# A change to a kernel

A Trainium2 kernel in Tile. Each change is traced through the code before it is run; then its result is given, and at the end why.

## The inputs

From the reference program:

~~~python
D_MODEL = 2048
BATCH = 1
SEQ = 256
DEPTH = 2
CTX_LEN = 256
GRID_W = 64
CHUNK = 128
EPS = 1e-6
A_HEADS = 4
A_DIM = 128
A_WIDTH = A_HEADS * A_DIM
B_HEADS = 8
B_KV_HEADS = 2
HEAD_DIM = 128
B_GROUP = B_HEADS // B_KV_HEADS
B_WIDTH = B_HEADS * HEAD_DIM
B_KV_WIDTH = B_KV_HEADS * HEAD_DIM
WINDOW = 128
ROPE_THETA = 10000.0
ROPE_FREQS = HEAD_DIM // 4
C_GROUPS = 4
C_DIM = 128
C_WIDTH = C_GROUPS * C_DIM
MIX_WIDTH = A_WIDTH + B_WIDTH + C_WIDTH
SPLIT_SIZES = (A_WIDTH, A_WIDTH, A_WIDTH, B_WIDTH, B_KV_WIDTH, B_KV_WIDTH, B_WIDTH, C_WIDTH, C_WIDTH)
IN_COLS = 3 * A_WIDTH + 2 * B_WIDTH + 2 * B_KV_WIDTH + 2 * C_WIDTH
NEG_INF = -1e30
kernel_name = "hybrid_gmlp_swa_fnet_diffusion_trunk"
_drawn_inputs = setup_inputs
def setup_inputs(seed: int = 0) -> dict:
    key = jax.random.key(seed)
    ks = jax.random.split(key, 20)
    nrm = jax.random.normal
    f32 = jnp.float32
    return {
        "x": nrm(ks[0], (BATCH, SEQ, D_MODEL), f32),
        "c": nrm(ks[1], (BATCH, D_MODEL), f32),
        "ctx": nrm(ks[2], (BATCH, CTX_LEN, D_MODEL), f32),
        "c_ctx": nrm(ks[3], (D_MODEL,), f32),
        "w_mod": nrm(ks[4], (DEPTH, D_MODEL, 3 * D_MODEL), f32) * D_MODEL ** -0.5,
        "b_mod": nrm(ks[5], (DEPTH, 3 * D_MODEL), f32) * 0.01,
        "g_pre": 1.0 + 0.01 * nrm(ks[6], (DEPTH, D_MODEL), f32),
        "g_post": 1.0 + 0.01 * nrm(ks[7], (DEPTH, D_MODEL), f32),
        "w_in": nrm(ks[8], (DEPTH, D_MODEL, IN_COLS), f32) * D_MODEL ** -0.5,
        "w_out": nrm(ks[9], (DEPTH, MIX_WIDTH, D_MODEL), f32) * MIX_WIDTH ** -0.5,
        "g_sgu": 1.0 + 0.01 * nrm(ks[10], (DEPTH, A_WIDTH), f32),
        "w_sgu": nrm(ks[11], (DEPTH, A_HEADS, CHUNK, CHUNK), f32) * CHUNK ** -0.5,
        "b_sgu": nrm(ks[12], (DEPTH, A_HEADS, CHUNK), f32) * 0.01,
        "sink": nrm(ks[13], (DEPTH, B_HEADS), f32) * 0.5,
        "w_fourier": nrm(ks[14], (DEPTH, C_GROUPS, C_DIM, C_DIM), f32) * C_DIM ** -0.5,
        "b_fourier": nrm(ks[15], (DEPTH, C_GROUPS, C_DIM), f32) * 0.01,
    }
def setup_inputs(seed=0):
    import zlib
    import numpy as np
    out = dict(_drawn_inputs(seed))
    spreads = {}
    factors = {'b_mod': 3.051,
     'g_pre': 5.301,
     'g_post': 7.411,
     'g_sgu': 8.0,
     'b_sgu': 8.0,
     'sink': 8.0,
     'b_fourier': 8.0}
    for name, (base, spread) in spreads.items():
        noise = np.random.default_rng([zlib.crc32(name.encode()), seed]).standard_normal(out[name].shape)
        drawn = base * np.exp(spread * noise) if base else spread * noise
        out[name] = __import__('jax').numpy.asarray(drawn.astype(out[name].dtype))
    for name, factor in factors.items():
        out[name] = (out[name] * factor).astype(out[name].dtype)
    return out
~~~

## The kernel

This version passes the check below. Parts that the changes do not touch are left out, as marked.

~~~python
from contextlib import ExitStack
import concourse.bass as bass
import concourse.tile as tile
from concourse import mybir
from concourse._compat import with_exitstack
F32 = mybir.dt.float32
F32R = mybir.dt.float32r
BF16 = mybir.dt.bfloat16
AF = mybir.ActivationFunctionType
ALU = mybir.AluOpType
P = 128
D = 2048
KT = D // P
S = 256
T = 2 * S
EPS = 1e-6
SCALE = 128 ** -0.5
NEG = -1e30
ORDER = [0, 1, 2, 3, 12, 13, 14, 15, 4, 5, 6, 7, 8, 9, 10, 11]
PAIRS, ALONE = [0], list(range(KT))
COL = dict(au=0, av=512, ag=1024, q=1536, k=2560, v=2816, bg=3072, cx=4096, cg=4608)
def units():
    u = []
    u += [("av", COL["av"], 512, 4 * i, 4) for i in range(4)]
    u += [("au01", COL["au"], 256, 8 * i, 8) for i in range(2)]
    u += [(f"au{h}", COL["au"] + 128 * h, 128, 0, 16) for h in (2, 3)]
    u += [(f"cx{h}", COL["cx"] + 128 * h, 128, 0, 16) for h in range(4)]
    u += [(f"ag{h}", COL["ag"] + 128 * h, 128, 0, 16) for h in range(4)]
# ... lines 29 to 34 left out
UNITS = units()
UIDX = {}
for _i, _u in enumerate(UNITS):
    UIDX.setdefault(_u[0], []).append(_i)
CONST = [("ident", 128), ("sel", 2), ("selq", 32), ("cos", 256), ("sin", 256), ("cc", 128), ("sc", 128),
# ... lines 40 to 44 left out
NCONST = _o
NFIRST = 162
NKEEP = COFF["m0"][0]
VEC = [("bmod", 48), ("gpre", 16), ("gpost", 16), ("gsgu", 4), ("bf", 4)]
# ... lines 49 to 52 left out
NVEC = _o
@with_exitstack
def trunk_kernel(ctx: ExitStack, tc: tile.TileContext, xT, xhalf, cT, wss, wsl, wmod, win, wout0, wout1, const, vec, rows,
                 wmat, bs, sink, out):
    nc = tc.nc
    V, A, G, PE, DMA = nc.vector, nc.scalar, nc.gpsimd, nc.tensor, nc.sync
    pool = ctx.enter_context(tc.tile_pool(name="sb", bufs=1))
    psum = ctx.enter_context(tc.tile_pool(name="ps", bufs=1, space=bass.MemoryType.PSUM))
    W2K = 7
    cnt = [0]
    def sb(shape, dt, tag, bufs=1):
        cnt[0] += 1
        return pool.tile(shape, dt, tag=tag, bufs=bufs, name=f"{tag}_{cnt[0]}")
    def w2k(shape, dt=F32):
        return sb(shape, dt, "w2k", W2K)
    def mm_ps(name="mm"):
        cnt[0] += 1
        return psum.tile([P, 512], F32, tag="mm", bufs=6, name=f"ps_{name}_{cnt[0]}")
    def ms_ps(name="ms"):
        cnt[0] += 1
        return psum.tile([P, 512], F32, tag="ms", bufs=2, name=f"ps_{name}_{cnt[0]}")
# ... lines 74 to 87 left out
        def __init__(self, n):
            self.n = n
        def __enter__(self):
            self.p = tc.cur_priority
            tc.cur_priority = self.p + self.n
        def __exit__(self, *a):
            tc.cur_priority = self.p
    def cc(name):
        o, w = COFF[name]
        return cst[:, o - P:o - P + w]
    def vc(l, name):
        o, w = VOFF[name]
        return vecs[:, l, o:o + w]
# ... lines 101 to 106 left out
    def mod_cols(l, cb, ps8):
        what, j0 = cb // 4, (cb % 4) * 4
        b = vc(l, "bmod")[:, cb * 4:cb * 4 + 4].unsqueeze(2).to_broadcast([P, 4, 2])
        sl = slice(j0, j0 + 4)
        if what == 0:
            V.tensor_tensor(out=sh[l][:, sl], in0=ps8, in1=b, op=ALU.add)
        else:
            dst = (gs[l] if what == 1 else gg0)[:, sl]
            g = vc(l, "gpre" if what == 1 else "gpost")[:, sl].unsqueeze(2).to_broadcast([P, 4, 2])
            V.scalar_tensor_tensor(out=dst, in0=ps8, scalar=1.0 if what == 1 else 0.0, in1=b,
                                   op0=ALU.add, op1=ALU.add)
            V.tensor_tensor(out=dst, in0=dst, in1=g, op=ALU.mult)
    def mod_start(k0, nk):
        ps = ms_ps("mod")
        n = 2 * P * nk
        for kg in range(4):
            src = wss[PAIRS.index(k0), kg] if nk == 2 else wsl[ALONE.index(k0), kg]
            if nk == 1:
                odd = ("hh14 hl14", "hh15 hl15") if k0 < 8 else ("yo0 yo1", "yo2 yo3")
                tags = (("mraw", "mraw", "macc", "vv"), ("mg", "mgl") + odd)[k0 % 2][kg]
            else:
                tags = " ".join(f"{t}{8 + 2 * kg + i}" for i in range(2) for t in ("hh", "hl"))
            tags = tags.split()
            ws, step = [], 4 // len(tags)
            for kk, tag in zip(range(0, 4, step), tags):
                w = sb([P, step, n], F32, tag, 2 if tag == "mraw" else 1)
                DMA.dma_start(w, src[:, kk:kk + step])
                ws += [w[:, i] for i in range(step)]
            for kk in range(4):
                PE.matmul(ps[32 * kk:32 * kk + 32, 0:n], cpad[:, kg * 4 + kk], ws[kk], start=kg == 0,
                          stop=kg == 3, tile_position=(0, 32 * kk))
            if kg < 3:
                yield
        r = w2k([P, n])
        V.transpose(r, ps[:, 0:n])
        yield
        ps = ms_ps("modc")
        rv = r.rearrange("p (j q c) -> p j q c", q=4, c=32)
        for q in range(4):
            PE.matmul(ps[32 * q:32 * q + 32, 0:4 * nk], cc("selq"), rv[:, :, q, 0:2], start=True, stop=True,
                      tile_position=(0, 32 * q))
        v = ps[:, 0:4 * nk].rearrange("p (j s) -> p j s", s=2)
        sl = slice(k0, k0 + nk)
        bm = vc(0, "bmod")
        def wide(c):
            return c.unsqueeze(2).to_broadcast([P, nk, 2])
        V.scalar_tensor_tensor(out=gs[0][:, sl], in0=v[:, 0:nk], scalar=1.0, in1=wide(bm[:, 16 + k0:16 + k0 + nk]),
                               op0=ALU.add, op1=ALU.add)
        V.tensor_tensor(out=gs[0][:, sl], in0=gs[0][:, sl], in1=wide(vc(0, "gpre")[:, sl]), op=ALU.mult)
        V.tensor_tensor(out=sh[0][:, sl], in0=v[:, nk:2 * nk], in1=wide(bm[:, sl]), op=ALU.add)
    def mod_dve(l, cb, red):
        acc = sb([P, 2, 512], F32, "macc")
        for kg in range(4):
            for kk in range(4):
                if kk % 2 == 0:
                    w = sb([P, 2, 512], F32, "mraw", 2)
                    DMA.dma_start(w, wmod[(cb - 8) if l == 0 else 4 + cb, kg][:, kk:kk + 2])
                for s in range(2):
                    c = cs[:, kg * 4 + kk, s:s + 1]
                    if kg == 0 and kk == 0:
                        V.tensor_scalar(out=acc[:, s], in0=w[:, kk % 2], scalar1=c, scalar2=None, op0=ALU.mult)
                    else:
                        V.scalar_tensor_tensor(out=acc[:, s], in0=w[:, kk % 2], scalar=c, in1=acc[:, s],
                                               op0=ALU.mult, op1=ALU.add)
                if kk % 2 and (kg < 3 or kk < 3):
                    yield
        t = sb([P, 2, 512], F32, "mraw", 2)
        for s in range(2):
            V.transpose(t[:, s], acc[:, s])
            V.tensor_reduce(out=red[:, s], in_=t[:, s].rearrange("p (b j) -> p b j", j=32),
                            axis=mybir.AxisListType.X, op=ALU.add)
        yield
    def mod_four(l, cbs):
        red = sb([P, 4, 2, 16], F32, "red", 2)
        for i, cb in enumerate(cbs):
            yield from mod_dve(l, cb, red[:, i])
        later.add(mod_end(l, cbs, red), 45.0)
    def mod_end(l, cbs, red):
        ps = ms_ps("modc")
        for q in range(4):
            PE.matmul(ps[32 * q:32 * q + 32, 0:32], cc("selq"),
                      red.rearrange("p c s (j q) -> p c s j q", q=4)[:, :, :, :, q], start=True, stop=True,
                      tile_position=(0, 32 * q))
        for i, cb in enumerate(cbs):
            mod_cols(l, cb, ps[:, 8 * i:8 * i + 8].rearrange("p (s j) -> p j s", s=2))
        yield 0.0
    def mod_gate1():
        for c, tag in enumerate(("ctrh", "ctrl", "nstrh", "nstrl")):
            acc = sb([P, 512], F32, tag)
            for kk in range(KT):
                if kk % 2 == 0:
                    w = sb([P, 2, 512], F32, "mraw", 2)
                    DMA.dma_start(w, wmod[12 + c, kk // 4][:, kk % 4:kk % 4 + 2])
                if kk == 0:
                    V.tensor_scalar(out=acc, in0=w[:, 0], scalar1=cs[:, 0, 0:1], scalar2=None, op0=ALU.mult)
                else:
                    V.scalar_tensor_tensor(out=acc, in0=w[:, kk % 2], scalar=cs[:, kk, 0:1], in1=acc,
                                           op0=ALU.mult, op1=ALU.add)
                if kk % 2 and kk < KT - 1:
                    yield
            g1.append(acc)
            yield
    def gate1(c):
        r = [sb([P, 512], F32, tag) for tag in ("ws", "bsb")]
        for i in range(2):
            DMA.dma_start(r[i], rows[None, i, c * 512:(c + 1) * 512].to_broadcast([P, 512]))
        ps = ms_ps("gate")
        PE.matmul(ps, ones, g1[c], start=True, stop=True)
        V.tensor_tensor(out=g1[c], in0=r[0], in1=ps, op=ALU.add)
        V.tensor_tensor(out=g1[c], in0=g1[c], in1=r[1], op=ALU.mult)
    def mod_rest():
        yield from mod_four(0, range(8, 12))
        yield from mod_four(1, range(4, 8))
        yield from mod_four(1, range(0, 4))
        while "acc" not in state:
            yield
        yield from mod_gate1()
    state = {"ctx": [], "phase": "", "owed": 0.0}
    mods = mod_rest()
    LAG = 400
    YF = [5.0, 2.8], [6.0, 5.2]
    RATE = dict(au0=2, cx0=2.2, ag0=2.2, cg0=2.2, k0=2, v0=2, q0=1.8, bg0=2.2, out0=2.8,
                k1=2.5, v1=2.5, q1=1, bg1=0.3, out1=1.4)
    NEAR = [0] * 14 + [1, 2, 3]
    LOADS = [1, 1, 1, 2, 1, 1, 1, 1, 1, 0, 2, 0, 1, 1, 1, 0]
    SPLITS = [1, 1, 1, 2, 0, 1, 0, 2, 1, 1, 0, 2, 0, 1, 1, 1]
    MIDDLE, NEXT = 3, 5
    LOWC = 60
    YT = 3.0
    GATES = {4: 0}, {0: 1}, {0: 2, 14: 3}, {}
    YH = 2.0
    NX, LATE = 4, 6
    YX, YR, YC, YE = 1.0, 0.8, 1.5, 5.0
    YQ, YA, YB = [5.5, 6.0], [10.0, 8.0], [3.8, 4.0]
    def pace():
        state["owed"] += RATE.get(state["phase"], 0.0) / 2
        while state["owed"] >= 1:
            state["owed"] -= 1
            with low(LAG), tc.issue_after(W.last.ins):
                next(mods, None)
    class Later:
        def __init__(self):
            self.now, self.tasks = 0.0, []
        def add(self, gen, delay=0.0):
            self.tasks.append([self.now + delay, gen])
        def step(self, t):
            d = next(t[1], None)
            if d is None:
                self.tasks.remove(t)
            else:
                t[0] = max(t[0], self.now) + d
        def tick(self, dt):
            self.now += dt
            for t in list(self.tasks):
                if t[0] <= self.now:
                    self.step(t)
        def flush(self):
            while self.tasks:
                self.step(min(self.tasks, key=lambda t: t[0]))
    later = Later()
    HELD = 3
    NHI, NLO, NRAW = 4, 4, 3
    TAIL = [(("mraw", 2), ("mraw", 2)), (("macc", 1), ("ws bsb", 1)),
            (("yo8 yo9", 1), ("yo10 yo11", 1)), (("yo12 yo13", 1), ("yo14 yo15", 1))]
    AU2 = [(("hh12 hl12", 1), ("hh13 hl13", 1)), (("yo4 yo5", 1), ("yo6 yo7", 1))]
    BACK = 8
    class Stream:
        AHEAD = 3
        def __init__(self):
            self.src, self.out, self.pos, self.stop = [], [], 0, 0
            self.raws = []
            self.place, self.behind = {}, {}
            for l in range(2):
                def half(name, i, h):
                    return win[l, UIDX[name][i], h]
                for i in range(2):
                    a = [half("av", 2 * i, 0), half("au01", i, 0), half("av", 2 * i, 1),
                         half("av", 2 * i + 1, 0), half("au01", i, 1), half("av", 2 * i + 1, 1)]
                    if l == 0:
                        a.insert(3 - i, half("au2", 0, i))
                        self.place[len(self.src) + 3 - i] = AU2[i]
                    self.src += a
                for i, u in enumerate(UNITS):
                    if u[0] not in ("av", "au01") + ("au2",) * (l == 0):
                        self.src += [win[l, i, 0], win[l, i, 1]]
                if l == 0:
                    self.src += [wout0[j, i] for j in range(KT) for i in range(2)]
                else:
                    self.src += [wout1[c, i] for c in range(4) for i in range(8)]
                if l == 0:
                    n = len(self.src) - 2 * HELD
                    self.place[n] = (("mraw", 2), ("mraw", 2))
                    self.place[n + 1] = (("macc", 1), ("mg", 1))
            for i, tags in enumerate(TAIL):
                self.place[len(self.src) - len(TAIL) + i] = tags
        def load(self):
            r = sb([P, 1024], F32, "raw", NRAW)
            DMA.dma_start(r, self.src[len(self.raws)])
            self.raws.append(r)
        def emitting(self, cut=1024):
            if len(self.raws) == len(self.out):
                self.load()
            n = len(self.out)
            r = self.raws[n]
            tags = self.place.get(n, (("whi", NHI), ("wlo", NLO)))
            hi, lo = ([sb([P, 1024 // len(t[0].split())], F32R, tag, t[1]) for tag in t[0].split()] for t in tags)
            self.out.append((hi, lo))
            cut = min(cut, 1024 // max(len(hi), len(lo)))
            for i in range(0, 1024, cut):
                c = slice(i, i + cut)
                ph, pl = part((hi, lo), c)
                with ExitStack() as after:
                    for i in self.behind.get(n, ()):
                        after.enter_context(tc.issue_after(i.ins))
                    A.copy(ph, r[:, c])
                yield
                self.last = V.tensor_tensor(out=pl, in0=r[:, c], in1=ph.bitcast(F32), op=ALU.subtract)
                yield
        def emit(self):
            for _ in self.emitting():
                pass
        def fetch(self):
            while len(self.out) < min(self.pos + 1 + (NEAR[self.pos] if self.pos < len(NEAR) else self.AHEAD), self.stop or len(self.src)):
                self.emit()
        def next(self):
            self.fetch()
            pace()
            self.pos += 1
            return self.out[self.pos - 1]
    W = Stream()
    def mm3(ps, st, mv, start, stop):
        PE.matmul(ps, st[0], mv[0], start=start, stop=False)
        PE.matmul(ps, st[0], mv[1], start=False, stop=False)
        PE.matmul(ps, st[1], mv[0], start=False, stop=stop)
    def part(w, c):
        def of(t):
            if not isinstance(t, list):
                return t[:, c]
            n = t[0].shape[-1]
            return t[c.start // n][:, c.start % n:c.start % n + c.stop - c.start]
        return of(w[0]), of(w[1])
    split = {}
    def split_into(hi, lo, src):
        A.copy(hi, src)
        V.tensor_tensor(out=lo, in0=src, in1=hi.bitcast(F32), op=ALU.subtract)
        return hi, lo
    def split_of(src, tag):
        n = src.shape[-1]
        return split_into(sb([P, n], F32R, tag + "h"), sb([P, n], F32R, tag + "l"), src)
    def rstd_cols(sums, n, dim):
        t = sb([P, 4], F32, "rs_a", 2)
        V.tensor_scalar(out=t[:, :n], in0=sums, scalar1=1.0 / dim, scalar2=EPS, op0=ALU.mult, op1=ALU.add)
        r = sb([P, 4], F32, "rs_b", 2)
        G.tensor_tensor(out=r[:, :n], in0=t[:, :n], in1=mhalf[:, :n], op=ALU.pow)
        return r
    def col_sums(ps, q, n, start=True, stop=True):
        if start:
            PE.matmul(ps[:, 0:n], ones, zero4[:, 0:n], start=True, stop=False)
        for j in range(n):
            PE.matmul(ps[:, j:j + 1], q[:, j * P:(j + 1) * P], ones[:, 0:1], start=False, stop=stop and j == n - 1)
    wz = sb([P, T], BF16, "join", 2)
    def warm(ps, n):
        for _ in range(n):
            PE.matmul(ps, wz[:, 0:P], wz, start=True, stop=True)
    def bcast(r, n):
        ps = ms_ps("rb")
        for j in range(n):
            PE.matmul(ps[:, j * P:(j + 1) * P], r[:, j:j + 1].to_broadcast([P, P]), ident, start=True, stop=True)
        return ps
    hh = [None] * KT
    hl = [None] * KT
    def new_h(k):
        hh[k] = sb([P, T], F32R, f"hh{k}")
        hl[k] = sb([P, T], F32R, f"hl{k}")
    def h_of(l, k, sl):
        if l == 0:
            return hh[k][:, sl], hl[k][:, sl]
        s, a = sl.start // S, sl.start % S
        t, b = (hh, hl)[s][k], a + sl.stop - sl.start
        return t[:, a:b], t[:, S + a:S + b]
# ... lines 387 to 393 left out
            V.scalar_tensor_tensor(out=t[:, sl], in0=yo[k][:, sl], scalar=gs[l][:, k, s:s + 1],
                                   in1=rb[:, rsl], op0=ALU.mult, op1=ALU.mult)
        for s in streams:
            sl = slice(s * S, (s + 1) * S)
            first = A.activation(h_of(l, k, sl)[0], t[:, sl], AF.Identity, bias=sh[l][:, k, s:s + 1])
        next(iter(between), None)
        for s in streams:
            sl = slice(s * S, (s + 1) * S)
            hi, lo = h_of(l, k, sl)
            last = V.scalar_tensor_tensor(out=lo, in0=t[:, sl], scalar=sh[l][:, k, s:s + 1],
                                          in1=hi.bitcast(F32), op0=ALU.add, op1=ALU.subtract)
        return first, last
    def add_sq(acc, src, sl, first):
        if first:
            A.activation(acc[:, sl], src, AF.Square)
        else:
            q = w2k([P, T])
            A.activation(q[:, sl], src, AF.Square)
            V.tensor_tensor(out=acc[:, sl], in0=acc[:, sl], in1=q[:, sl], op=ALU.add)
    FULL, LAT, CTX = slice(0, T), slice(0, S), slice(S, T)
    PASS = 0.648 / T
    def tunit(n, sl=None):
        sl = slice(0, n) if sl is None else sl
        ps = mm_ps("t")
        for k in range(KT):
            if k % 8 == 0:
                w = W.next()
            c = slice((k % 8) * P, (k % 8 + 1) * P)
            mm3(ps[:, sl], part(w, c), (hh[k][:, sl], hl[k][:, sl]), k == 0, k == KT - 1)
            later.tick(PASS * n)
        return ps
    def mm2(ps, w, h, k):
        PE.matmul(ps, w[0], h, start=k == 0, stop=False)
        PE.matmul(ps[:, 0:S], w[1], h[:, 0:S], start=False, stop=k == KT - 1)
    def joined(ps):
        t = sb([P, S], F32, "join", 2)
        A.copy(t, ps[:, S:T])
        V.tensor_tensor(out=t, in0=t, in1=ps[:, 0:S], op=ALU.add)
        return t
    def tunit1(streams):
        pss = [mm_ps("t") for _ in streams]
        for k in range(KT):
            if k % 8 == 0:
                w = W.next()
            for s, ps in zip(streams, pss):
                mm2(ps, part(w, slice((k % 8) * P, (k % 8 + 1) * P)), (hh, hl)[s][k], k)
                later.tick(PASS * S)
        return [joined(ps) for ps in pss]
    def hold_unit(ws, sl):
        ps = mm_ps("t")
        for k in range(KT):
            c = slice((k % 8) * P, (k % 8 + 1) * P)
            mm3(ps[:, sl], part(ws[k // 8], c), (hh[k][:, sl], hl[k][:, sl]), k == 0, k == KT - 1)
            later.tick(PASS * (sl.stop - sl.start))
        return ps
    blocks = [(k, 2) for k in range(0, 8, 2)] + [(k, 1) for k in range(8, KT)]
    def layer(l):
        last = l == 1
        n = S if last else T
        nt = n // P
        ysl = (lambda k: y1[k] if k < 4 else yo[k][:, S:T]) if last else (lambda k: yo[k])
        y1 = {}
        if last:
            a = sb([P, 4, 256], F32, "macc")
            c = [sb([P, 2, S], F32, f"kt{j}") for j in range(2)]
            for j in range(4):
                y1[j], y1[12 + j] = a[:, j], c[j // 2][:, j % 2]
        ytmp = (lambda k: y1.get(k)) if last else ysl
        av = [mm_ps("av") for _ in range(nt)]
        au = [mm_ps("au") for _ in range(2)] + [ms_ps("au") for _ in range(1 - l)]
        ws_ = {}
        def take(k, which=(0,)):
            for i in which:
                if k % (2, 4, 8)[i] == 0:
                    ws_[i] = W.next()
        def start_av(k, ts):
            avw = ws_[0]
            c = slice((k % 2) * 512, (k % 2 + 1) * 512)
            for t in ts:
                sl = slice(t * P, (t + 1) * P)
                mm3(av[t], h_of(l, k, sl), part(avw, c), k == 0, k == KT - 1)
        def start_au(k, heads=(0, 1, 2)):
            for j in heads[:3 - l]:
                if j == 2:
                    c, auw = slice((k % 8) * P, (k % 8 + 1) * P), ws_[2]
                else:
                    c, auw = slice((k % 4) * 256 + j * P, (k % 4) * 256 + (j + 1) * P), ws_[1]
                if last:
                    mm2(au[j], part(auw, c), hh[k], k)
                else:
                    mm3(au[j], part(auw, c), (hh[k], hl[k]), k == 0, k == KT - 1)
            later.tick(PASS * 512 * nt + PASS * n * 2)
        if l == 0:
            for k in range(KT):
                m = mod_start(k + 1, 1) if k + 1 < KT else iter([None] * 4)
                def mods_next():
                    for _ in range(4):
                        next(m)
                    for _ in range(LOADS[k]):
                        W.load()
                def h_next():
                    todo = SPLITS[k]
                    if k + 1 < KT:
                        list(m)
                        e = W.emitting(512) if todo else iter(())
                        next(e, None)
                        make_h(0, k + 1, rb0, [0, 1], e)
                        list(e)
                        todo -= todo > 0
                    for _ in range(todo):
                        W.emit()
                if k % 2 == 0:
                    take(k)
                if k >= NEXT:
                    mods_next()
                    start_av(k, range(nt))
                    if k == KT - 2:
                        first_stage.close()
                    h_next()
                    if k >= KT - 2:
                        for _ in range(2):
                            with low(LAG), tc.issue_after(W.last.ins):
                                next(mods)
                    take(k, (1, 2))
                    start_au(k)
                elif k == 0:
                    start_av(0, range(nt))
                    mods_next()
                    warm(au[2], 3)
                    h_next()
                    warm(au[2], 6)
                    take(0, (1,))
                    start_au(0, (0, 1))
                elif k < MIDDLE:
                    start_av(k, range(nt))
                    take(k, (1,))
                    start_au(k, (0,))
                    mods_next()
                    start_au(k, (1,))
                    h_next()
                    if k == 2:
                        ws_[2] = W.next()
                        for i in range(k + 1):
                            start_au(i, (2,))
                else:
                    start_av(k, range(nt // 2))
                    mods_next()
                    start_av(k, range(nt // 2, nt))
                    h_next()
                    take(k, (1,))
                    start_au(k)
        for i, (k0, nk) in enumerate(blocks if l else ()):
            for k in range(k0, k0 + nk):
                made = make_h(1, k, rbs[0], [0])
            if i == 0:
                W.behind = {len(W.out): made, len(W.out) + 1: made}
                with tc.issue_after(made[0].ins), tc.issue_after(made[1].ins):
                    state["late"]()
            take(k0, (0, 1))
            start_av(k0, range(nt))
            if nk == 2:
                start_au(k0)
                start_av(k0 + 1, range(nt))
            start_au(k0 + nk - 1)
        if l == 0:
            for k in range(KT):
                yo[k] = sb([P, T], F32, f"yo{k}")
            DMA.dma_start(cst[:, NFIRST - P:], const[:, NFIRST:NKEEP])
            with low(LOWC):
                for name in ("m0", "ct", "nst"):
                    o, w = COFF[name]
                    raw = w2k([P, w])
                    DMA.dma_start(raw, const[:, o:o + w])
                    if w == P:
                        split[name] = sb([P, P], F32R, f"{name}r")
                        A.copy(split[name], raw)
                    else:
                        split[name] = split_of(raw, f"{name}r")
        ws = sb([P, 4, P], F32, "ws")
        DMA.dma_start(ws, wmat[l, 0])
        wf = w2k([P, 4, P])
        DMA.dma_start(wf, wmat[l, 1])
        bsb = sb([P, 4, P], F32, "bsb")
        DMA.dma_start(bsb, bs[l][None].to_broadcast([P, 4, P]))
        skb = sb([P, 8], F32, "skb")
        DMA.dma_start(skb, sink[l][None].to_broadcast([P, 8]))
        nskb = sb([P, 8], F32, "nskb")
        V.tensor_scalar(out=nskb, in0=skb, scalar1=-1.0, scalar2=None, op0=ALU.mult)
        def branch_a():
            vt = [w2k([P, 512]) for _ in range(nt)]
            ss = sb([P, 4], F32, "ss")
            for j in range(len(au)):
                A.activation(ytmp(j), joined(au[j]) if last else au[j], AF.Gelu_apprx_tanh)
            for t in range(nt):
                A.activation(vt[t], av[t], AF.Gelu_apprx_tanh)
            for t in range(nt):
                A.activation(av[t], vt[t], AF.Square, accum_out=ss[:, t:t + 1])
            r = rstd_cols(ss[:, 0:nt], nt, 512)
            for t in range(nt):
                V.tensor_scalar(out=vt[t], in0=vt[t], scalar1=r[:, t:t + 1], scalar2=None, op0=ALU.mult)
            yield 11.0 if l == 0 else 7.0
            for h in range(4):
                ps = ms_ps("mix")
                for t in range(nt):
                    PE.matmul(ps[:, t * P:(t + 1) * P], vt[t][:, h * P:(h + 1) * P], ws[:, h], start=True, stop=True)
                m = w2k([P, nt, P])
                V.scalar_tensor_tensor(out=m, in0=ps[:, 0:n].rearrange("p (t q) -> p t q", q=P),
                                       scalar=vc(l, "gsgu")[:, h:h + 1],
                                       in1=bsb[:, h].unsqueeze(1).to_broadcast([P, nt, P]),
                                       op0=ALU.mult, op1=ALU.add)
                V.tensor_tensor(out=ytmp(h), in0=ytmp(h), in1=m.rearrange("p t q -> p (t q)"), op=ALU.mult)
                yield (4.0 if h == 1 else 2.0) if l == 0 else (7.0 if h == 1 else 2.0)
        mg = sb([P, 4, 2, P], F32R, "mg"), sb([P, 4, 2, P], F32R, "mgl")
        def fourier_mats():
            for j, nm in enumerate(("cc", "sc")):
                ps = ms_ps("mg")
                PE.matmul(ps, cc(nm), wf.rearrange("p g d -> p (g d)"), start=True, stop=True)
                split_into(mg[0][:, :, j], mg[1][:, :, j], ps.rearrange("p (g d) -> p g d", d=P))
            yield 0.0
        def fourier(g, ps):
            e = w2k([P, n // S, 2, P])
            p2 = ps[:, 0:n].rearrange("p (s t) -> p s t", t=S)
            A.copy(e[:, :, :, 0:1], ps[:, 0:n].rearrange("p (s j t) -> p s j t", j=2, t=P)[:, :, :, 0:1])
            back = w2k([P, n // S, P])
            A.copy(back, p2[:, :, P:S])
            for j, op in enumerate((ALU.add, ALU.subtract)):
                V.tensor_tensor(out=e[:, :, j, 1:P], in0=p2[:, :, 1:P], in1=back[:, :, P - 1:0:-1], op=op)
            x = split_into(w2k([P, n], F32R), w2k([P, n], F32R), e.rearrange("p s j t -> p (s j t)"))
            yield YF[l][0]
            z = mm_ps("z")
            mgg = [m[:, g].rearrange("p a b -> p (a b)") for m in mg]
            for s in range(n // S):
                a = ms_ps("f1")
                for j in range(2):
                    t = 2 * s + j
                    mm3(a[:, j * 256:(j + 1) * 256], part(x, slice(t * P, (t + 1) * P)), mgg, True, True)
                a1 = w2k([P, 2, P], F32R), w2k([P, 2, P], F32R)
                split_into(*a1, a.rearrange("p (q d) -> p q d", d=P)[:, 0::3])
                split_into(a1[0][0:1, 1], a1[1][0:1, 1], a[0:1, 256:384])
                yield YF[l][1]
                zs = z[:, s * S:(s + 1) * S]
                for j, nm in enumerate(("ct", "nst")):
                    mm3(zs, [m[:, j] for m in a1], split[nm], j == 0, j == 1)
            A.activation(ytmp(12 + g), z[:, 0:n], AF.Identity, bias=vc(l, "bf")[:, g:g + 1])
        def rope(hi, lo, ps, ctx=None):
# ... lines 639 to 654 left out
        def attention(h, ps):
# ... lines 656 to 660 left out
            for b in range(2):
                s = mm_ps("sc")
                mm3(s, part(q, slice(b * P, (b + 1) * P)), kt[g], True, False)
                mask = (identr, split["m0"]) if b == 0 else (split["m0"], identr)
                PE.matmul(s[:, (1 - b) * P:(2 - b) * P], *mask, start=False, stop=True)
                sc.append((s, T))
                V.tensor_reduce(out=mx[:, b:b + 1], in_=s, axis=mybir.AxisListType.X, op=ALU.max)
            if not last:
                s = mm_ps("scc")
                for b in range(2):
                    mm3(s[:, b * S:(b + 1) * S], part(q, slice(S + b * P, S + (b + 1) * P)),
                        part(kt[g], CTX), True, True)
                sc.append((s, S))
                V.tensor_reduce(out=mx[:, 2:4], in_=s.rearrange("p (b k) -> p b k", k=S),
                                axis=mybir.AxisListType.X, op=ALU.max)
            nm = sb([P, 4], F32, "nm", 2)
            V.tensor_scalar(out=nm[:, :nt], in0=mx[:, :nt], scalar1=-SCALE, scalar2=nskb[:, h:h + 1],
                            op0=ALU.mult, op1=ALU.min)
            es = sb([P, 4], F32, "es", 2)
            A.activation(es[:, :nt], nm[:, :nt], AF.Exp, bias=skb[:, h:h + 1])
            den = sb([P, 4], F32, "den", 2)
            prob = []
            for i, (s, w) in enumerate(sc):
# ... lines 684 to 688 left out
                prob.append(p)
            V.tensor_tensor(out=den[:, :nt], in0=den[:, :nt], in1=es[:, :nt], op=ALU.add)
            V.reciprocal(den[:, :nt], den[:, :nt])
            for i, (s, w) in enumerate(sc):
                for b in range(T // w):
# ... lines 694 to 698 left out
            def pv(half):
                for j in range(2):
                    kk = 2 * half + j
                    dst, kv = (o[:, LAT], kk) if half < 2 else (o[:, CTX], 2 + j)
                    mm3(dst, part(vv, slice(kv * 256 + g * P, kv * 256 + (g + 1) * P)),
                        part(pts[half], slice(j * S, (j + 1) * S)), kk in (0, 4), kk in (3, 5))
# ... lines 705 to 721 left out
        def gate(k, ps):
            assert not last or k < 4 or k in state["ctx"]
            th = w2k([P, n])
            A.activation(th, ps[:, 0:n], AF.Tanh, scale=0.5)
            V.scalar_tensor_tensor(out=th, in0=th, scalar=1.0, in1=ps[:, 0:n], op0=ALU.add, op1=ALU.mult)
            V.scalar_tensor_tensor(out=ysl(k), in0=th, scalar=0.5, in1=ysl(k) if 4 <= k < 12 else ytmp(k), op0=ALU.mult, op1=ALU.mult)
        later.add(branch_a())
        later.add(fourier_mats(), 3.0)
        later.tick(0.0)
        state["phase"] = f"au{l}"
        for h in range(len(au), 4):
            ps = tunit1([0])[0] if last else tunit(n)
            A.activation(ytmp(h), ps[:, 0:n], AF.Gelu_apprx_tanh)
# ... lines 735 to 786 left out
    def o_evac(j, ps, o, acc, streams, first):
        for s in streams:
            sl = slice(s * S, (s + 1) * S)
            A.activation(o[:, sl], ps[:, sl], AF.Copy, scale=gg0[:, j, s:s + 1])
        sl = slice(streams[0] * S, (streams[-1] + 1) * S)
        add_sq(acc, ps[:, sl], sl, first)
    def out_proj():
# ... lines 794 to 799 left out
        held = []
        W.stop = len(W.src) // 2
        state["phase"] = ""
        for j in range(KT - HELD, KT):
            held.append([W.next(), W.next()])
            ps = hold_unit(held[-1], LAT)
            yo[j] = sb([P, T], F32, f"yo{j}")
            o_evac(j, ps, yo[j], acc, [0], False)
        later.add(boundary(acc), 1.0)
        for j in range(KT - HELD, KT):
            ps = hold_unit(held[j - KT + HELD], CTX)
            if j < KT - 1:
                with low(200):
                    o_evac(j, ps, yo[j], acc, [1], False)
        state["late"] = lambda: o_evac(KT - 1, ps, yo[KT - 1], acc, [1], False)
        W.stop = 0
        later.flush()
# ... lines 817 to 819 left out
        def turn():
            for j, tag in enumerate(("vv", "mg", "mgl", "kt0 kt1")):
                tag = tag.split()
                tl = [sb([P, 2 // len(tag), 512], F32, t) for t in tag]
                for t in range(2):
                    x1[j, t] = tl[0][:, t] if len(tl) == 1 else tl[t][:, 0]
                    ps = ms_ps("x1")
                    for i in range(4):
                        PE.transpose(ps[:, i * P:(i + 1) * P], yo[4 * j + i][:, t * P:(t + 1) * P], ident)
                    A.copy(x1[j, t], ps)
                    yield YT
# ... lines 831 to 835 left out
        def products(c, k, t, ps):
            ts = slice(t * P, (t + 1) * P)
            mm3(ps, (hh[k][:, ts], hl[k][:, ts]), part(w[k // 2], slice((k % 2) * 512, (k % 2 + 1) * 512)),
                k == 0, k == KT - 1)
        def evac(c, t, ps):
            gy[c, t] = sb([P, 512], F32, f"yo{2 * c + t}")
            A.activation(w2k([P, 512]), ps, AF.Square, accum_out=sums[:, t, c:c + 1])
            if c < 3:
                V.tensor_tensor(out=gy[c, t], in0=ps, in1=g1[c], op=ALU.mult)
            if c == 2:
                V.tensor_reduce(out=tot[:, t:t + 1], in_=sums[:, t, 0:3], axis=mybir.AxisListType.X, op=ALU.add)
                V.tensor_scalar(out=tot[:, t:t + 1], in0=tot[:, t:t + 1], scalar1=1.0 / D, scalar2=EPS,
                                op0=ALU.mult, op1=ALU.add)
# ... lines 849 to 884 left out
    def rms_of(s, acc, wait):
        ps = ms_ps("rs")
        col_sums(ps, acc, 2)
        r = rstd_cols(ps[:, 0:2], 2, D)
        yield wait
        return bcast(r, 2)[:, 0:S]
    def boundary(acc):
        x0s = []
        def load():
            x0s.append(sb([P, 4, S], F32, "raw", NRAW))
            DMA.dma_start(x0s[-1], xhalf[0, len(x0s) - 1])
        for _ in range(2):
            load()
        r0 = yield from rms_of(0, acc[:, LAT], 2.2)
        cs_ps = mm_ps("rs2")
        pend = []
        for k in range(KT):
            if k in (4, 8):
                load()
            V.tensor_tensor(out=yo[k][:, LAT], in0=yo[k][:, LAT], in1=r0, op=ALU.mult)
            (G if k % 2 else V).tensor_tensor(out=yo[k][:, LAT], in0=yo[k][:, LAT], in1=x0s[k // 4][:, k % 4],
                                              op=ALU.add)
            q = w2k([P, S])
            A.activation(q, yo[k][:, LAT], AF.Square)
            pend.append(q)
            if k % NX == NX - 1:
                yield YX
                for i, q in enumerate(pend):
                    kk = k + 1 - len(pend) + i
                    c = slice(32 * (kk % 4), 32 * (kk % 4) + 32)
                    PE.matmul(cs_ps[c, 0:S], ones[:, 0:32], q, start=kk < 4, stop=kk >= KT - 4,
                              tile_position=(0, 32 * (kk % 4)))
                pend = []
        row = w2k([P, S])
        V.tensor_copy(row, cs_ps[:, 0:S])
        yield YR
        ps = ms_ps("rs")
        for j in range(2):
            PE.matmul(ps[:, j:j + 1], row[:, j * P:(j + 1) * P], cc("sel")[:, 0:1], start=True, stop=True)
        r = rstd_cols(ps[:, 0:2], 2, D)
        yield 2.4
        rb = bcast(r, 2)
        r = sb([P, S], F32, "rbs", 2)
        V.tensor_copy(r, rb[:, 0:S])
        rbs[0] = r
    def boundary_ctx(acc):
        r = sb([P, S], F32, "rbs", 2)
        r0 = yield from rms_of(1, acc[:, CTX], 3.2)
        A.copy(r, r0)
        acc1 = acc[:, CTX]
        for k in range(KT + LATE):
            if k < KT:
                V.tensor_tensor(out=yo[k][:, CTX], in0=yo[k][:, CTX], in1=r, op=ALU.mult)
                G.dma_start(yo[k][:, CTX], xhalf[1, k // 4][:, k % 4], accum_op=ALU.add)
            i = k - LATE
            if i >= 0:
                q = w2k([P, S]) if i else acc1
                A.activation(q, yo[i][:, CTX], AF.Square)
                if i:
                    V.tensor_tensor(out=acc1, in0=acc1, in1=q, op=ALU.add)
            if k % 2:
                yield YC
        yield YE
        r0 = yield from rms_of(1, acc1, 4.0)
        r = sb([P, S], F32, "rbs", 2)
        V.tensor_copy(r, r0)
        for i, k in enumerate([12, 13, 14, 15] + list(range(12))):
            make_h(1, k, r, [1])
            state["ctx"].append(k)
            if i % 2:
                yield YH
    LOWB = 100
    def lowered(gen):
        while True:
            with low(LOWB):
                d = next(gen, None)
            if d is None:
                return
            yield d
    def after_start(l):
        if l == 1:
            later.add(lowered(boundary_ctx(state["acc"])))
    EN = mybir.EngineType
    first_stage = ExitStack()
    with tc.manual_schedule(engines={EN.PE}):
        first_stage.enter_context(tc.manual_schedule(engines={EN.DVE, EN.Activation, EN.SP}))
        DMA.dma_start(ct, cT)
        for k in range(KT):
            DMA.dma_start(yo[k], xT[k])
        raw = w2k([P, NFIRST])
        DMA.dma_start(raw, const[:, 0:NFIRST])
        DMA.dma_start(vecs, vec)
        V.memset(wz, 0.0)
        A.activation(cs, ct, AF.Silu)
        V.tensor_copy(cpad[:, :, 0:2], cs)
        sq, idle = mm_ps("rs2"), mm_ps("idle")
        for k in range(KT):
            q = w2k([P, T])
            A.activation(q, yo[k], AF.Square)
            warm(idle, 1)
            c = slice(32 * (k % 4), 32 * (k % 4) + 32)
            PE.matmul(sq[c], ones[:, 0:32], q, start=k < 4, stop=k >= KT - 4, tile_position=(0, 32 * (k % 4)))
        A.copy(identr, raw[:, 0:P])
        A.copy(cst[:, 0:NFIRST - P], raw[:, P:])
        row = w2k([P, T])
        A.copy(row, sq)
        m = mod_start(0, 1)
        next(m)
        warm(idle, 2)
        ps = ms_ps("rs")
        for j in range(4):
            PE.matmul(ps[:, j:j + 1], row[:, j * P:(j + 1) * P], cc("sel")[:, 0:1], start=True, stop=True)
        r0 = rstd_cols(ps[:, 0:4], 4, D)
        next(m)
        warm(idle, 2)
        rb = bcast(r0, 4)
        rb0 = sb([P, T], F32, "acc")
        A.copy(rb0, rb)
        next(m)
        next(m)
        W.load()
        warm(idle, 3)
        list(m)
        warm(idle, 4)
        e = W.emitting(512)
        next(e)
        make_h(0, 0, rb0, [0, 1], e)
        list(e)
        layer(0)
        state["acc"] = out_proj()
        layer(1)
        finish()
def _consts():
    import numpy as np
    f = np.float32
    t, d = np.arange(S), np.arange(P)
    freqs = (f(10000.0) ** (-np.arange(32, dtype=f) / f(32))).astype(f)
    pos = np.stack([t // 64, t % 64]).astype(f)
    ang = (pos[:, :, None] * freqs).astype(f)
    axis, half, fr = d // 64, (d // 32) % 2, d % 32
    a = ang[axis, :, fr]
    cos, sin = np.cos(a), np.sin(a) * np.where(half == 0, -1.0, 1.0)[:, None]
    i, j = np.arange(P)[:, None], np.arange(P)[None, :]
    m0 = np.where(j <= i, 0.0, NEG)
    w = 2 * np.pi * ((i * j) % P) / P
    u = 2 * np.pi * ((t[:, None] * t[None, :]) % S) / S
    nrm = 1.0 / np.sqrt(S * P)
    ctm, nst = np.cos(u[:P]) * nrm, -np.sin(u[:P]) * nrm
    nst[0] = np.cos(u[P]) * nrm
    sel = np.stack([d % 32 == 0, d % 32 == 1], 1)
    selq = np.where(i % 32 == np.arange(32)[None, :], 1.0, 0.0)
    tab = dict(cos=cos, sin=sin, ident=np.eye(P), m0=m0, cc=np.cos(w), sc=np.sin(w), ct=ctm, nst=nst,
               sel=sel, selq=selq)
    return np.concatenate([tab[n].astype(f) for n, _ in CONST], 1)
def kernel(x, c, ctx, c_ctx, w_mod, b_mod, g_pre, g_post, w_in, w_out, g_sgu, w_sgu, b_sgu, sink,
           w_fourier, b_fourier):
    import numpy as np
    import concourse.bacc as _bacc
    import concourse.tile as _tile
    from concourse import mybir as _mybir
    from concourse.bass_utils import run_bass_kernel_spmd as _run
    A = np.ascontiguousarray
    x, c, ctx, c_ctx, w_mod, b_mod, g_pre, g_post, w_in, w_out, g_sgu, w_sgu, b_sgu, sink, w_fourier, b_fourier = (
        np.asarray(v) for v in (x, c, ctx, c_ctx, w_mod, b_mod, g_pre, g_post, w_in, w_out, g_sgu, w_sgu, b_sgu,
                                sink, w_fourier, b_fourier))
    xs = np.stack([x[0].T, ctx[0].T])
    arrays = {
        "xT": A(np.concatenate([xs[0], xs[1]], 1).reshape(KT, P, T)),
        "xhalf": A(xs.reshape(2, 4, 4, P, S).transpose(0, 1, 3, 2, 4)),
        "cT": A(np.stack([c[0], c_ctx]).reshape(2, KT, P).transpose(2, 1, 0)),
        "wss": A(w_mod[0, :, :2 * D].reshape(4, 4, P, 2, 8, 256)[:, :, :, ::-1, [k // 2 for k in PAIRS]]
                 .transpose(4, 0, 2, 1, 3, 5).reshape(len(PAIRS), 4, P, 4, 512)),
        "wsl": A(w_mod[0, :, :2 * D].reshape(4, 4, P, 2, KT, P)[:, :, :, ::-1, ALONE]
                 .transpose(4, 0, 2, 1, 3, 5).reshape(len(ALONE), 4, P, 4, 256)),
        "wmod": A(w_mod.reshape(2, 4, 4, P, 12, 512).transpose(0, 4, 1, 3, 2, 5).reshape(24, 4, P, 4, 512)[8:]),
        "win": A(np.stack([np.stack([
            w_in[l, k0 * P:(k0 + kn) * P, c0:c0 + w].reshape(kn, P, w).transpose(1, 0, 2)
            .reshape(P, 2, 1024).transpose(1, 0, 2) for _, c0, w, k0, kn in UNITS]) for l in range(2)])),
        "wout0": A(w_out[0].reshape(KT, P, KT, P)[ORDER]
                   .reshape(2, 8, P, KT, P).transpose(3, 0, 2, 1, 4).reshape(KT, 2, P, 1024)),
        "wout1": A(w_out[1].reshape(KT, P, 4, 512)[ORDER]
                   .reshape(8, 2, P, 4, 512).transpose(3, 0, 2, 1, 4).reshape(4, 8, P, 1024)),
        "const": A(_consts()),
        "vec": A(np.concatenate([b_mod.reshape(2, 48, P), g_pre.reshape(2, 16, P), g_post.reshape(2, 16, P),
                                 g_sgu.reshape(2, 4, P), b_fourier], 1).transpose(2, 0, 1)),
        "rows": A(np.stack([b_mod[1, 2 * D:], g_post[1]])),
        "wmat": A(np.stack([w_sgu.transpose(0, 3, 1, 2), w_fourier.transpose(0, 2, 1, 3)], 1)),
        "bs": A(b_sgu),
        "sink": A(sink),
    }
    nc = _bacc.Bacc("TRN2", target_bir_lowering=False, num_devices=1)
    ins, args = {}, []
    for name, a in arrays.items():
        ins[f"in_{name}_dram"] = a
        args.append(nc.dram_tensor(f"in_{name}_dram", a.shape, _mybir.dt.from_np(a.dtype), kind="ExternalInput").ap())
    args.append(nc.dram_tensor("out_0_dram", (S, D), _mybir.dt.from_np(np.dtype("float32")),
# ... lines 1081 to 1087 left out
~~~

## The check

Each version is built for the chip and then run in the instruction-level simulator with its race detector on. The run must end, and the outputs must be finite and agree with the reference within bounds. A version can fail by a data race, a semaphore race, a deadlock, NaN or inf, wrong values, a read of memory that it has not written, or a refusal by the build. The simulator fills memory that was never written with NaN and refuses most reads of bytes that still belong to an earlier tile. Tile gives a tile its slot at its first write; tiles of one tag take their slots in the order in which the code first writes them, while other ready work may be reordered; a deadlock over slots is found when the kernel is built.

## Change 1, to the kernel above

~~~diff
--- before.py
+++ after.py
@@ -230,7 +230,7 @@
     NEAR = [0] * 14 + [1, 2, 3]
     LOADS = [1, 1, 1, 2, 1, 1, 1, 1, 1, 0, 2, 0, 1, 1, 1, 0]
     SPLITS = [1, 1, 1, 2, 0, 1, 0, 2, 1, 1, 0, 2, 0, 1, 1, 1]
-    MIDDLE, NEXT = 3, 5
+    MIDDLE, NEXT = 3, 9
     LOWC = 60
     YT = 3.0
     GATES = {4: 0}, {0: 1}, {0: 2, 14: 3}, {}
@@ -486,10 +486,10 @@
         if l == 0:
             for k in range(KT):
                 m = mod_start(k + 1, 1) if k + 1 < KT else iter([None] * 4)
-                def mods_next():
-                    for _ in range(4):
+                def mods_next(pieces=4, loads=True):
+                    for _ in range(pieces):
                         next(m)
-                    for _ in range(LOADS[k]):
+                    for _ in range(LOADS[k] if loads else 0):
                         W.load()
                 def h_next():
                     todo = SPLITS[k]
@@ -525,12 +525,16 @@
                     take(0, (1,))
                     start_au(0, (0, 1))
                 elif k < MIDDLE:
-                    start_av(k, range(nt))
+                    start_av(k, range(nt // 2))
+                    mods_next(2, False)
+                    start_av(k, range(nt // 2, nt))
+                    mods_next(2)
                     take(k, (1,))
                     start_au(k, (0,))
-                    mods_next()
+                    h_next()
                     start_au(k, (1,))
-                    h_next()
+                    if k == 1:
+                        warm(au[2], 4)
                     if k == 2:
                         ws_[2] = W.next()
                         for i in range(k + 1):
@@ -540,7 +544,7 @@
                     mods_next()
                     start_av(k, range(nt // 2, nt))
                     h_next()
-                    take(k, (1,))
+                    take(k, (1, 2))
                     start_au(k)
         for i, (k0, nk) in enumerate(blocks if l else ()):
             for k in range(k0, k0 + nk):
@@ -981,7 +985,8 @@
         for k in range(KT):
             q = w2k([P, T])
             A.activation(q, yo[k], AF.Square)
-            warm(idle, 1)
+            if k % 4 == 0:
+                warm(idle, 6)
             c = slice(32 * (k % 4), 32 * (k % 4) + 32)
             PE.matmul(sq[c], ones[:, 0:32], q, start=k < 4, stop=k >= KT - 4, tile_position=(0, 32 * (k % 4)))
         A.copy(identr, raw[:, 0:P])
~~~

### Trace

1. The hunks.
- `NEXT = 9`: layer-0 trips k=5..8 leave the `k >= NEXT` branch for the final `else`.
- `mods_next(pieces=4, loads=True)`: splits the four `next(m)` steps and makes the `W.load()` calls (tag `raw`, 3 slots) optional.
- `k < MIDDLE` (k=1,2): the av matmuls are halved around two modulation pieces, `h_next()` moves ahead of `start_au(k, (1,))`, and `warm(au[2], 4)` is added at k=1 (a bank of tag `ms`).
- `else`: `take(k, (1, 2))` replaces `take(k, (1,))`.
- Prologue: `warm(idle, 6)` at k%4==0 replaces one warm per k (a bank of tag `mm`).

2. Which queues see a new order? `start_av` and `start_au` issue only PE matmuls, plus `later.tick`. `mods_next` issues DMAs, matmuls and a `V.transpose`. `h_next` issues DVE and ACT work and the small `modc` matmuls. In old and new code `mods_next` work precedes `h_next` work inside each k. The streams of SP, ACT and DVE in this stage therefore keep their order, and only PE is rearranged. What remains is whether some PE instruction now needs a result that depends on a later PE instruction.

3. Generator counting for k=1. `mod_start(2, 1)` yields after kg=0, 1 and 2, then after the transpose. `mods_next(2, False)` runs kg=0 and kg=1 with no load. `mods_next(2)` runs kg=2, then kg=3 with the transpose, then `LOADS[1]` = 1 load. `list(m)` in `h_next` runs the rest: `modc` matmuls and the `gs`/`sh` writes. That is four steps and one load, as before. k=2 is alike. Both have k+1 < 16, so `m` is a real generator, and the iter of four Nones occurs only at k=15, in the NEXT branch with four steps.

4. Is any weight unit taken from the wrong place? For l=0 the source order is 0 av, 1 au01, 2 av, 3 au2, 4 av, 5 au01, 6 av, 7 av, 8 au01, 9 au2, 10 av, 11 av, 12 au01, 13 av. Takes:
- k=0: 0 and 1.
- k=2: 2, then `ws_[2] = W.next()` gives 3.
- k=4: 4, then 5; in the `else`, 4%8 is nonzero, so index 2 is untouched.
- k=6: 6.
- k=8: 7 by the early `take(k)`, then 8 and 9 by `take(k, (1, 2))`.

The last is exactly what the wider take is for: with the old `(1,)`, unit 9 would have been missed at k=8. Trips 3, 5 and 7 take nothing. The sequence matches the source list.

5. Are units emitted before they are taken, and are their slots free? Unit 0 is emitted in the prologue. `SPLITS` gives 1 at k=0, 2 at k=1, 3 at k=2, 4 and 5 at k=3, 6 at k=5, 7 and 8 at k=7, 9 at k=8, 10 at k=9. Unit 3 is taken after `h_next` at k=2, and unit 9 after `h_next` at k=8, so neither forces an extra fetch.
`whi` has four slots, and units 3 and 9 are placed elsewhere. Unit 5 (k=3) needs unit 0, last read by av at k=1. Unit 6 (k=5) needs unit 2, last read by av at k=3. Unit 7 (k=7) needs unit 1, last read by au at k=3. Unit 8 needs unit 4, read at k=4,5. Unit 10 (k=9) needs unit 6, read at k=6,7. Every last reader is earlier in PE program order than anything that waits on the emission. No cycle arises.

6. Does moving `h_next` before `start_au(k, (1,))` at k=1,2 change what that call reads? It reads `hh[k]`, `hl[k]` and `ws_[1]` (unit 1). `h_next` produces `hh[k+1]`, and at k=1,2 emits units 2 and 3, neither replacing unit 1. The `modc` matmul waits for the transpose, which depends on kg=0..3, already issued on PE. Thus PE cannot wait on itself.

7. Halved av at k=5..8: `start_av(k, range(2))` before `mods_next` needs `hh[k]`, made in `h_next` at k-1, and `ws_[0]`, taken at the top of trip 4, 6 or 8. Both exist. Each `av[t]` is its own bank with its own start at k=0 and stop at k=15, so interleaving modulation matmuls in another bank does not clear its bits; the Trainium skill's PSUM page limits a first matmul's clear to the bank and quadrants it writes. All four t are still covered once per k.

8. The `ms` slots: `au[2]` holds one from k=0's `warm(au[2], 3)`, and `mod`/`modc` tiles alternate through the other. The `modc` first write waits for the transpose of `mod`; the next `mod` first write waits for DVE reads of `modc`. Those reads are in `h_next` of the previous trip and need only earlier PE work. Of the mod DMA buffers, `mraw`, `macc`, `vv`, `mg` and `mgl` are freed by matmuls of k0-2, also earlier.

9. Does `warm(au[2], 4)` at k=1 destroy a sum? Trips 0 and 1 call `start_au` only with heads 0 and 1. Head 2 begins at k=2 with `for i in range(k + 1): start_au(i, (2,))`, and i=0 passes start=True, replacing the warm zeros. Trips 0,1,2 are caught up there, and from k=3 `start_au(k)` covers all heads. The warm precedes the group, so nothing is lost. `wz` was cleared by `V.memset(wz, 0.0)`; it is BF16 [128,128] by [128,512], one bank, legal.

10. Prologue warms: k=0,4,8,12 give 24 matmuls into `idle`, first at k=0 before the first `sq` write, so the first-write order is unchanged. `idle` is separate from `sq`, whose four quadrants still start at k<4 and stop at k>=12. Nothing reads `idle`.

11. `first_stage.close()` at k=14 and the two `next(mods)` at k=14,15 stay in the `k >= 9` branch and are reached. `start_au` calls per trip, and hence `later` ticks, are unchanged too. `make_h` is partly left out, but its calls and their order on DVE and ACT are the same.

12. Weighing: no fault found. The riskiest access is the extra warm into `au[2]`, closed by the start=True of `start_au(0, (2,))` at k=2. Next is unit 9 at k=8, closed by `take(k, (1, 2))` after `h_next`. The change reorders PE work only, with dependencies pointing backwards, so the forecast is a pass.

Verdict before the run: it passes the check (chance of passing: 95 in 100).

### Result

The version passed the check. It also gave the right result on a Trainium2 chip.

## Why change 1 passed

A near version deadlocked:

~~~text
DeadlockException: Deadlock detected!
Tile hl12_245_1174 (needed by I-1181, InstTensorScalarPtr from kernel.py::403) is waiting for a slot of tag 'hl12' of pool 'sb' (bufs=1); all of that tag's slots are held by hl12_116_501.
Tile raw_268_1296 (needed by I-1297, InstDMACopy from kernel.py::304) is waiting for a slot of tag 'raw' of pool 'sb' (bufs=3); all of that tag's slots are held by raw_229_1081, raw_230_1083, raw_257_1229.
Tile mraw_292_1413 (needed by I-1414, InstDMACopy from kernel.py::163) is waiting for a slot of tag 'mraw' of pool 'sb' (bufs=2); all of that tag's slots are held by mraw_263_1270, mraw_264_1276.
[cut]
~~~

From that version to this one:

~~~diff
--- before.py
+++ after.py
@@ -545,5 +545,5 @@
                     start_av(k, range(nt // 2, nt))
                     h_next()
-                    take(k, (1,))
+                    take(k, (1, 2))
                     start_au(k)
         for i, (k0, nk) in enumerate(blocks if l else ()):
~~~

The fragile place is trip k=8. With `MIDDLE, NEXT = 3, 9` it runs in the final `else`, and `k % (2, 4, 8)[i] == 0` makes it the only trip after k=2 where a new `ws_[2]` is due. `take(k, (1, 2))` takes source units 8 and 9 there. Unit 3, which `AU2[0]` places in `hh12 hl12` and `hh13 hl13`, is then last read at k=7.

The near version took only `(1,)`. `ws_[2]` stayed on unit 3, and `start_au` for k=8 to 15 kept reading it. Its columns `(k % 8) * P` from 512 up, used at k=12 to 15, lie in `hl12` and `hl13`. The new `hl[12]` is written by `make_h(0, k + 1, ...)` in trip k=11, before those reads, and needs the single `hl12` slot. `start_au(12)` in turn reads `hl[12]`, so the cycle closes.

The message names this wait: `hl12_245_1174` behind `hl12_116_501`. The holder is unit 3's tile: in the printed code only `AU2[0]` takes tag `hl12` before the new `hl[12]`, since `mod_start` is called only with `nk` = 1. The `raw` and `mraw` waits are likely consequences. The deciding rule comes from the code (`AU2`, one slot per tag) and the message. PE order adds no other backward wait: both `mods_next` pieces still precede `h_next`.

The trace in hindsight. The forecast was right. Step 4 decided it: it recounts the source list and finds that `take(k, (1, 2))` takes units 8 and 9 at k=8, while the old `(1,)` would miss unit 9. The near version confirms that this line is essential. The trace did not follow the miss to its effect, the held `hl12`. Step 5 says only that units 3 and 9 are "placed elsewhere" and leaves their release unchecked. Unit 3 is free after k=7. Unit 9 goes to `yo4` to `yo7`, whose old contents `make_h` last needs by k=6. Step 11 rests partly on the left-out body of `make_h`. The pass settles the doubts about slot order, the warm into `au[2]` and the reordered PE work; the chip run also gave the right result.

To carry over. When a loop threshold moves trips into another branch, list which periodic takes fall in the moved trips. For each weight handle kept too long, check whether its tile sits in a tag that a later write of the same stage needs.
